# A change to a kernel

A Trainium2 kernel in Tile for eight cores. Each change is traced through the code before it is run; then its result is given, and at the end why.

## The inputs

From the reference program:

~~~python
D_MODEL = 1024
BATCH = 1
SEQ = 128
DEPTH = 1
DEC_BATCH = 1
DEC_SEQ = 512
PAST_LEN = 256
GRID_W = 64
CONV_WIDTH = 512
CONV_K = 3
NA_HEADS = 8
NA_HEAD_DIM = 64
NA_WIDTH = NA_HEADS * NA_HEAD_DIM
WIN_H = 8
WIN_W = 16
COL_BLOCK = 16
COL_BAND = 32
PEER_HEADS = 8
PEER_KEY_DIM = 256
N_KEYS = 128
N_EXPERTS = N_KEYS * N_KEYS
PEER_TOPK = 16
PEER_BLOCK = 128
LN_EPS = 1e-5
NEG_INF = -1e30
ALPHA = (2 * DEPTH) ** 0.25
BETA = (8 * DEPTH) ** -0.25
IN_COLS = 3 * CONV_WIDTH + 3 * NA_WIDTH + 2 * D_MODEL
IN_SPLITS = (CONV_WIDTH, 2 * CONV_WIDTH, 3 * CONV_WIDTH,
             3 * CONV_WIDTH + NA_WIDTH, 3 * CONV_WIDTH + 2 * NA_WIDTH,
             3 * CONV_WIDTH + 3 * NA_WIDTH, 3 * CONV_WIDTH + 3 * NA_WIDTH + D_MODEL)
kernel_name = "hybrid_flow_shortconv_natten_peer_step"
_drawn_inputs = setup_float32
def setup_float32(seed: int = 0) -> dict:
    key = jax.random.key(0)
    ks = jax.random.split(key, 24)
    def nrm(k, shape, s):
        return jax.random.normal(k, shape, jnp.float32) * s
    cache_shape = (DEC_BATCH, DEPTH, PAST_LEN, NA_HEADS, NA_HEAD_DIM)
    return {
        'x_prompt': nrm(ks[0], (BATCH, SEQ, D_MODEL), 1.0),
        'x_sample': nrm(ks[1], (DEC_BATCH, DEC_SEQ, D_MODEL), 1.0),
        'cache_k': nrm(ks[2], cache_shape, 1.0),
        'cache_v': nrm(ks[3], cache_shape, 1.0),
        'c': nrm(ks[4], (DEC_BATCH, D_MODEL), 1.0),
        'c_ctx': nrm(ks[5], (D_MODEL,), 1.0),
        'w_ada': nrm(ks[6], (DEPTH, D_MODEL, 6 * D_MODEL), 0.5 * D_MODEL ** -0.5),
        'b_ada': nrm(ks[7], (DEPTH, 6 * D_MODEL), 0.02),
        'w_in': nrm(ks[8], (DEPTH, D_MODEL, IN_COLS), D_MODEL ** -0.5),
        'conv_w': nrm(ks[9], (DEPTH, CONV_K, CONV_WIDTH), CONV_K ** -0.5),
        'w_conv_out': nrm(ks[10], (DEPTH, CONV_WIDTH, D_MODEL), CONV_WIDTH ** -0.5),
        'w_na_out': nrm(ks[11], (DEPTH, NA_WIDTH, D_MODEL), NA_WIDTH ** -0.5),
        'rpb': nrm(ks[12], (DEPTH, NA_HEADS, 2 * WIN_H - 1, 2 * WIN_W - 1), 0.1),
        'w_o': nrm(ks[13], (DEPTH, D_MODEL, D_MODEL), BETA * D_MODEL ** -0.5),
        'ln1_g': 1.0 + nrm(ks[14], (DEPTH, D_MODEL), 0.02),
        'ln1_b': nrm(ks[15], (DEPTH, D_MODEL), 0.02),
        'w_query': nrm(ks[16], (DEPTH, D_MODEL, PEER_HEADS * PEER_KEY_DIM), D_MODEL ** -0.5),
        'sub_keys': nrm(ks[17], (DEPTH, PEER_HEADS, 2, N_KEYS, PEER_KEY_DIM // 2), (PEER_KEY_DIM // 2) ** -0.5),
        'expert_u': nrm(ks[18], (DEPTH, N_EXPERTS, D_MODEL), D_MODEL ** -0.5),
        'expert_v': nrm(ks[19], (DEPTH, N_EXPERTS, D_MODEL), BETA),
        'ln2_g': 1.0 + nrm(ks[20], (DEPTH, D_MODEL), 0.02),
        'ln2_b': nrm(ks[21], (DEPTH, D_MODEL), 0.02),
    }
def setup_float32(seed=0):
    import zlib
    import numpy as np
    out = dict(_drawn_inputs(seed))
    spreads = {}
    factors = {'cache_k': 7.762, 'cache_v': 6.773, 'rpb': 64.0, 'ln2_g': 8.702, 'ln2_b': 8.108}
    for name, (base, spread) in spreads.items():
        noise = np.random.default_rng([zlib.crc32(name.encode()), seed]).standard_normal(out[name].shape)
        drawn = base * np.exp(spread * noise) if base else spread * noise
        out[name] = __import__('jax').numpy.asarray(drawn.astype(out[name].dtype))
    for name, factor in factors.items():
        out[name] = (out[name] * factor).astype(out[name].dtype)
    return out
def setup_inputs():
    return {k: jnp.asarray(v).astype(jnp.bfloat16) for k, v in setup_float32(0).items()}
~~~

## The kernel

This version passes the check below. Parts that the changes do not touch are left out, as marked.

~~~python
import numpy as np
import ml_dtypes
import concourse.bass as bass
import concourse.tile as tile
from concourse import mybir
BF = mybir.dt.bfloat16
F32 = mybir.dt.float32
U32 = mybir.dt.uint32
OP = mybir.AluOpType
AF = mybir.ActivationFunctionType
AX = mybir.AxisListType
GROUPS = [list(range(8))]
TG = [(0, 32), (32, 80)]
ALPHA = 2.0 ** 0.25
EPS = 1e-5
NEG = -1e30
def input_shard_spec():
    c8 = ("core_a", "core_b", "hbm")
    return {
        "w_ada": (None, None, c8),
        "b_ada": (None, c8),
        "conv_w": (None, None, c8),
# ... lines 23 to 32 left out
def _window_mask():
    qc = np.arange(64)[:, None]
    kc = np.arange(64)[None, :]
    cs = np.clip(qc - 8, 0, 48)
    inw = (kc >= cs) & (kc < cs + 16)
    m = np.where(inw, 0.0, NEG)
    m = m[::-1]
    return np.concatenate([m, m], 0).astype(ml_dtypes.bfloat16)
def kernel(tc, ins, outs):
    nc = tc.nc
    V, S, G, PE, SY = nc.vector, nc.scalar, nc.gpsimd, nc.tensor, nc.sync
# ... lines 44 to 47 left out
    sel_d = nc.inline_tensor(np.tile(np.eye(16), (8, 1)).astype(ml_dtypes.bfloat16))
    rpb_d = nc.dram_tensor("rpb_scratch", (15, 128), BF)
    x_p, x_s = ins["x_prompt"][0], ins["x_sample"][0]
    def exchange(out, src, pattern, kind):
        with tc.collective(replica_groups=GROUPS, shared_outs=[out], sems=1) as cc:
            (recv,) = cc.sems
            inc = cc.remote_dma_broadcast_einops(out, src, remote_sem=recv, **{kind: pattern})
            cc.wait_inc(recv, inc, acquire=[out])
    from contextlib import ExitStack
    with ExitStack() as ctx:
        ctx.enter_context(nc.allow_low_precision(reason="bf16 operands"))
        W = ctx.enter_context(tc.sbuf_pool(name="W", bufs=1))
        psA = ctx.enter_context(tc.psum_pool(name="psA", bufs=2))
        psT = ctx.enter_context(tc.psum_pool(name="psT", bufs=2))
        psG = ctx.enter_context(tc.psum_pool(name="psG", bufs=1))
        def pa():
            return psA.tile([128, 2, 512], F32, tag="A", name="pa")
        def pt(shape, dt=F32):
            return psT.tile(shape, dt, tag="t", name="pt")
        UN = ctx.enter_context(tc.sbuf_pool(name="UN", bufs=6))
        T1 = ctx.enter_context(tc.sbuf_pool(name="T1", bufs=1))
        T2 = ctx.enter_context(tc.sbuf_pool(name="T2", bufs=2))
        ph1 = ExitStack()
        E1 = ph1.enter_context(tc.sbuf_pool(name="E1", bufs=1))
        def after(inst, prev):
            tc.add_manual_dep(inst.ins, prev.ins.name, mybir.DependencyInfo(mybir.DependencyClass.Sync, mybir.DependencyReason.DATA), reason="order loads")
        def order(inst, prev):
            tc.add_manual_dep(inst.ins, prev.ins.name, mybir.DependencyInfo(mybir.DependencyClass.NoSync, mybir.DependencyReason.DATA), reason="issue order")
        gated = []
        tail = {}
        def on(key, inst):
            if key in tail:
                order(inst, tail[key])
            tail[key] = inst
            return inst
        def run(insts):
            on("pe", insts[0])
            tail["pe"] = insts[-1]
        def dv(inst):
            return on("dve", inst)
        def ac(inst):
            return on("act", inst)
        warm = W.tile([128, 1], F32, name="warm")
        V.memset(warm[:], 0.0)
        S.activation(warm[:], warm[:], AF.Tanh)
        cin = E1.tile([128, 2, 8], BF, name="cin")
        SY.dma_start(out=cin[:, 0, :], in_=ins["c_ctx"][:].rearrange("(p k) -> p k", k=8))
        S.dma_start(out=cin[:, 1, :], in_=ins["c"][0].rearrange("(p k) -> p k", k=8))
        wada = E1.tile([128, 8, 768], BF, tag="big16", name="wada")
# ... lines 97 to 100 left out
        rp = E1.tile([15, 128], BF, name="rp")
        V.memset(rp[:], 0.0)
        S.dma_start(out=rp[:, 48:79], in_=ins["rpb"][0, 0])
        bada = E1.tile([1, 768], BF, name="bada")
        SY.dma_start(out=bada[:], in_=ins["b_ada"][:, :])
        S.dma_start(out=rpb_d[:, :], in_=rp[:])
        ident = W.tile([128, 128], BF, name="ident")
        SY.dma_start(out=ident[:], in_=ident_d[:, :])
        xn_ = E1.tile([128, 5, 1024], BF, tag="big10", name="xnat")
        SY.dma_start(out=xn_[:, 0, :], in_=x_p[:, :])
# ... lines 111 to 113 left out
        bias = E1.tile([128, 16, 64], BF, name="bias")
        V.memset(bias[:], 0.0)
        flip = E1.tile([128, 128], BF, name="flip")
        skew = bass.AP(rpb_d, 0, [[1, 64], [128, 15], [1, 64]])
        mask = E1.tile([128, 64], BF, name="mask")
        prm = E1.tile([32, 128], BF, name="prm")
        prc = E1.tile([3, 128], BF, name="prc")
        V.memset(prc[:], 0.0)
        kc_n = E1.tile([128, 2, 64], BF, name="kcn")
        vc_n = E1.tile([128, 2, 64], BF, name="vcn")
        win = E1.tile([128, 8, 5, 128], BF, name="win")
# ... lines 125 to 134 left out
        gated.append(SY.dma_start(out=kc_n[:], in_=ins["cache_k"][0, 0, :, 0, :].rearrange("(c p) d -> p c d", p=128)))
        gated.append(SY.dma_start(out=vc_n[:], in_=ins["cache_v"][0, 0, :, 0, :].rearrange("(c p) d -> p c d", p=128)))
        gated.append(SY.dma_start(out=prc[:, 64:128], in_=ins["conv_w"][0]))
        for n, nm in enumerate(["ln1_g", "ln1_b", "ln2_g", "ln2_b"]):
            gated.append(SY.dma_start(out=prm[8 * n:8 * n + 8, :], in_=ins[nm][0].rearrange("(n p) -> n p", p=128)))
        gated.append(SY.dma_start(out=win[:, :, 3, :], in_=wv[:, :, bass.ds(pid * 128 + 3072, 128)]))
        gated.append(SY.dma_start(out=win[:, :, 4, :], in_=wv[:, :, bass.ds(pid * 128 + 4096, 128)]))
        wcn = E1.tile([128, 8, 128], BF, name="wcn")
        gated.append(SY.dma_start(out=wcn[0:64], in_=ins["w_na_out"][0].rearrange("(r p) c -> p r c", p=64)))
        gated.append(SY.dma_start(out=wcn[64:128], in_=ins["w_conv_out"][0].rearrange("(r p) c -> p r c", p=64)))
        wo = E1.tile([128, 8, 1024], BF, tag="big16", name="wo")
        wo_v = ins["w_o"][0].rearrange("(k p) c -> p k c", p=128)
        woloads = [SY.dma_start(out=wo[:, q, :], in_=wo_v[:, q, :]) for q in range(4)]
        xo = E1.tile([80, 1024], BF, name="xo")
        gated.append(SY.dma_start(out=xo[0:16, :], in_=x_p[bass.ds(pid * 16, 16), :]))
# ... lines 150 to 152 left out
        sk = E1.tile([128, 2, 128], BF, name="sk")
        wq = E1.tile([128, 8, 256], BF, name="wq")
        skload = SY.dma_start(out=sk[:], in_=ins["sub_keys"][0, 0].rearrange("h k d -> k h d"))
        SY.dma_start(out=wq[:], in_=ins["w_query"][0].rearrange("(k p) c -> p k c", p=128))
        sel = W.tile([128, 16], BF, name="sel")
        SY.dma_start(out=sel[:], in_=sel_d[:, :])
        UT = W.tile([128, 8, 2048], BF, name="UT")
        uloads = []
        un_tiles = []
        for q in range(16):
            un = UN.tile([128, 1024], BF, tag="un", name="un")
# ... lines 164 to 167 left out
        ones2 = W.tile([1, 2], BF, name="ones2")
        V.memset(ones2[:], 1.0)
        onesb = W.tile([128, 128], BF, name="onesb")
        V.memset(onesb[:], 1.0 / 1024)
        epst = W.tile([128, 1], F32, name="epst")
        V.memset(epst[:], EPS)
        iot = W.tile([128, 128, 16], BF, name="iot")
        io_a = G.iota(iot[:], pattern=[[1, 128], [0, 16]], base=0, channel_multiplier=0, allow_small_or_imprecise_dtypes=True)
        io16 = W.tile([128, 16, 16], BF, name="io16")
        io_b = G.iota(io16[:], pattern=[[1, 16], [0, 16]], base=0, channel_multiplier=0, allow_small_or_imprecise_dtypes=True)
        cth = E1.tile([128, 2, 8], F32, name="cth")
        S.activation(cth[:], cin[:], AF.Tanh, scale=0.5)
        csl = E1.tile([128, 2, 8], F32, name="csl")
        V.tensor_scalar(csl[:], cth[:], 0.5, 0.5, op0=OP.mult, op1=OP.add)
        csb = E1.tile([128, 2, 8], BF, name="csb")
# ... lines 183 to 189 left out
        mown = E1.tile([128, 12], F32, name="mown")
# ... lines 191 to 193 left out
        mods = W.tile([128, 8, 12], F32, name="mods")
        exchange(mods[:], mown[:], "R p f -> S p R f", "repeat")
        md = mods[:].rearrange("p r (m c) -> p (r m) c", c=2)
        xT = W.tile([128, 8, 640], BF, tag="A0", name="xT")
# ... lines 198 to 205 left out
        pf_ = psG.tile([128, 512], F32, tag="h", name="pfill")
        for i in range(8):
            PE.matmul(pf_[:], ident[:], xn_[:, 4, 0:512], start=True, stop=True)
        sc1p = E1.tile([128, 8, 2], F32, name="sc1p")
        got_mods = V.tensor_scalar_add(sc1p[:], md[:, 8:16, :], 1.0)
        uT = W.tile([128, 8, 768], BF, tag="A1", name="uT")
# ... lines 212 to 220 left out
        SEG = [(1, 0, 0, 128), (0, 0, 128, 512)]
        SEGR = [SEG[1], SEG[0]]
        pj = {}
        def proj(ch, part, ks=range(8)):
            if ch not in pj:
                pj[ch] = pa()
            o, n = [(128, 512), (0, 128)][part]
            run([PE.matmul(pj[ch][:, part, 0:n], win[:, k, ch, :], uT[:, k, o:o + n], start=(k == 0), stop=(k == 7)) for k in ks])
            return pj[ch]
        qx = E1.tile([128, 640], BF, name="qx")
        kb = E1.tile([128, 640], BF, name="kb")
        vc = E1.tile([128, 640], BF, name="vc")
        qT, kT, vT = qx[0:64], kb[0:64], vc[0:64]
        hS = E1.tile([128, 640 + 4], BF, name="hS")
        V.memset(hS[:], 0.0)
        vn = E1.tile([128, 5, 64], BF, name="vn")
        HO = {0: 1, 128: 131, 256: 259}
# ... lines 238 to 244 left out
        cwT = E1.tile([128, 3], F32, name="cwT")
# ... lines 246 to 248 left out
        kcT = E1.tile([64, 256], BF, name="kcT")
# ... lines 250 to 254 left out
        AT = ph1.enter_context(tc.sbuf_pool(name="AT", bufs=2))
        yT = E1.tile([128, 640], BF, name="yT")
        ybig = E1.tile([128, 5120], BF, tag="big10", name="yall")
        yall = [ybig[:, 0:2048].rearrange("p (r n) -> p r n", r=8), ybig[:, 2048:5120].rearrange("p (r n) -> p r n", r=8)]
        CG = [(0, 256), (256, 640)]
        gth = [E1.tile([128, 2, b - a], F32, name=f"gth{g}") for g, (a, b) in enumerate(CG)]
        st = {}
# ... lines 262 to 277 left out
        def a_max(m):
            ap, nk, q0 = st[m]
            mx = AT.tile([128, 1], F32, tag="mx", name="mx")
            dv(V.tensor_reduce(mx[:], ap, axis=AX.XY if nk == 768 else AX.X, op=OP.max, negate=True))
            st[m] = (ap, nk, q0, mx)
        def a_exp(m):
            ap, nk, q0, mx = st[m]
            pr = AT.tile([128, nk], BF, tag=f"pr{nk}", name="pr")
            sm = AT.tile([128, 1], F32, tag="sm", name="sm")
            dst = pr[:].rearrange("p (a b) -> p a b", a=2) if nk == 768 else pr[:]
            ac(S.activation(dst, ap, AF.Exp, bias=mx[:], scale=1.0, accum_out=sm[:]))
            st[m] = (pr, nk // 128, q0, sm)
        def a_turn(m):
            pr, nch, q0, sm = st[m]
            rs = AT.tile([128, 1], F32, tag="rs", name="rs")
            dv(V.reciprocal(rs[:], sm[:]))
            ptr = psG.tile([128, nch, 128], BF, tag="g", name="ptr")
            run([PE.transpose(ptr[:, c, :], pr[:, c * 128:(c + 1) * 128], ident[:]) for c in range(nch)])
            prT = AT.tile([128, nch, 128], BF, tag=f"prT{nch}", name="prT")
            dv(V.tensor_copy(prT[:], ptr[:]))
            st[m] = (prT, nch, q0, rs)
        def a_values(m):
            prT, nch, q0, rs = st[m]
            po = pt([128, 64])
            run([PE.matmul(po[:], prT[:, c, :], vn[:, 0, :] if m < 0 else vn[:, c + 1, :] if c < 4 else vc_n[:, c - 4, :],
                           start=(c == 0), stop=(c == nch - 1)) for c in range(nch)])
            yn = AT.tile([128, 64], BF, tag="yn", name="yn")
            ac(S.mul(yn[:], po[:], rs[:]))
            st[m] = (yn, q0)
        def a_out(m):
            yn, q0 = st[m]
            py = pt([64, 128], BF)
            run([PE.transpose(py[:], yn[:], ident[:])])
            ac(S.copy(yT[0:64, q0:q0 + 128], py[:]))
        def gate_mm(g, i, ks=range(8)):
            a, b = CG[g]
            if g == 0:
                if i == 0 and 0 in ks:
                    st["g"] = psG.tile([128, 2, 256], F32, tag="h", name="pgate")
                p = st["g"][:, i]
            else:
                pg = psG.tile([128, 384], F32, tag="h", name="pgate")
                p = pg[:]
            run([PE.matmul(p, win[:, k, 3 + i, :], uT[:, k, a:b], start=(k == 0), stop=(k == 7)) for k in ks])
            st["g", g, i] = p
        def gate_act(g, i):
            if g == 0:
                ac(S.activation(gth[g][:], st["g"][:], AF.Tanh, scale=0.5))
            else:
                ac(S.activation(gth[g][:, i], st["g", g, i], AF.Tanh, scale=0.5))
        def conv(g):
            if g == 0:
                pcw = pt([128, 2, 128])
                run([PE.matmul(pcw[:, c], dg[64:128, i, :], hS[64:128, HO[128 * c] - 1 + i:HO[128 * c] - 1 + i + 128], start=(i == 0), stop=(i == 2))
                     for c in range(2) for i in range(3)])
            else:
                pcw = psG.tile([128, 384], F32, tag="h", name="pcw")
                run([PE.matmul(pcw[:], dg[64:128, i, :], hS[64:128, HO[256] - 1 + i:HO[256] - 1 + i + 384], start=(i == 0), stop=(i == 2)) for i in range(3)])
            a, b = CG[g]
            src = pcw[64:128].rearrange("p c n -> p (c n)") if g == 0 else pcw[64:128]
            dv(V.tensor_tensor(yT[64:128, a:b], src, kb[64:128, a:b], op=OP.mult))
        dg = E1.tile([128, 3, 128], BF, name="dg")
        proj(2, 0, range(4))
# ... lines 341 to 344 left out
        for i in range(3):
            dv(V.tensor_scalar(dg[64:128, i, :], ident[64:128, :], cwT[64:128, i:i + 1], None, op0=OP.mult))
        a_max(-1)
        a_max(0)
# ... lines 349 to 379 left out
        prmT = W.tile([128, 32], F32, name="prmT")
        def cmap(name, base):
            t = (W if name == "ga2m" else E1).tile([128, 8, 80], BF, name=name)
            for c, (a, b) in enumerate([(0, 16), (16, 80)]):
                on("pool", G.tensor_copy(t[:, :, a:b], base(c).unsqueeze(2).to_broadcast([128, 8, b - a])))
            return t
        ga1h = W.tile([128, 8, 2], F32, name="ga1h")
        V.tensor_scalar(ga1h[:], md[:, 16:24, :], 0.5, None, op0=OP.mult)
        a2 = W.tile([128, 8, 2], F32, name="a2")
        b2 = W.tile([128, 8, 2], F32, name="b2")
        V.tensor_scalar_add(a2[:], md[:, 32:40, :], 1.0)
        lg = prmT[:, 0:8].unsqueeze(2).to_broadcast([128, 8, 2])
        lb = prmT[:, 8:16].unsqueeze(2).to_broadcast([128, 8, 2])
        ga1m = cmap("ga1m", lambda c: ga1h[:, :, c])
        ga2m = cmap("ga2m", lambda c: md[:, 40:48, c])
        gate_mm(0, 1, range(3, 8))
        gate_act(0, 0)
        a_max(2)
        a_turn(1)
        a_exp(2)
        gate_mm(1, 0)
        dv(V.tensor_copy(prmT[:], pp[:]))
        dv(V.tensor_tensor(b2[:], a2[:], lb, op=OP.mult))
        dv(V.tensor_tensor(b2[:], b2[:], md[:, 24:32, :], op=OP.add))
        dv(V.tensor_tensor(a2[:], a2[:], lg, op=OP.mult))
        a_scores(3)
        a_values(1)
# ... lines 407 to 409 left out
        a_exp(3)
        gate_act(1, 0)
        un_n = [0]
        def utrans():
            i = un_n[0]
            un_n[0] += 1
            p = psG.tile([128, 8, 128], BF, tag="gh"[i % 2], name="pu")
            run([PE.transpose(p[:, k, :], un_tiles[i][:, k * 128:(k + 1) * 128], ident[:]) for k in range(8)])
            ac(S.copy(UT[:, :, i * 128:(i + 1) * 128], p[:]))
        mr = []
        def merge(g):
            a, b = CG[g]
            n = b - a
            p = pa()
            mm = []
            for r in range(8):
                mm.append(PE.matmul(p[:, 1, 0:n], wcn[0:64, r, :], yall[g][0:64, r, :], start=(r == 0), stop=(r == 7)))
                mm.append(PE.matmul(p[:, 0, 0:n], wcn[64:128, r, :], yall[g][64:128, r, :], start=(r == 0), stop=(r == 7)))
            run(mm)
            mm_ = E1.tile([128, 2, 384], F32, tag="f1", name="mm_")
            for i in range(2):
                dv(V.scalar_tensor_tensor(mm_[:, i, 0:n], gth[g][:, i], 1.0, p[:, i, 0:n], op0=OP.add, op1=OP.mult))
            mt = E1.tile([128, 8, n // 8], BF, name=f"mt{g}")
            dv(V.tensor_tensor(mt[:].rearrange("p r (t s) -> p t r s", s=16), mm_[:, 0, 0:n].rearrange("p (t r s) -> p t r s", r=8, s=16),
                               mm_[:, 1, 0:n].rearrange("p (t r s) -> p t r s", r=8, s=16), op=OP.add))
            mr.append(E1.tile([128, 8, n // 8], BF, name=f"mr{g}"))
            exchange(mr[g][:], mt[:], "R p S f -> S p R f", "rearrange")
        def ones_sum(xin, ncol):
            ps = pt([128, ncol])
            run([PE.matmul(ps[:], onesb[:], xin[:, n, :], start=(n == 0), stop=(n == 7)) for n in range(8)])
            return ps
        def ln_centre(pool, xin, pmn, ncol, tag):
            xc = pool.tile([128, 8, ncol], BF, tag=tag + "xc", name="lnxc")
            dv(V.tensor_tensor(xc[:], xin, pmn[:].unsqueeze(1).to_broadcast([128, 8, ncol]), op=OP.subtract))
            sq = (D2 if pool is not W else E1).tile([128, 8, ncol], BF, tag=tag + "sq", name="lnsq")
            dv(V.tensor_tensor(sq[:], xc[:], xc[:], op=OP.mult))
            return xc, sq
        def ln_rstd(pool, pvr, ncol, tag):
            sd = pool.tile([128, ncol], F32, tag=tag + "sd", name="lnsd")
            ac(S.activation(sd[:], pvr[:], AF.Sqrt, bias=epst[:], scale=1.0))
            dv(V.reciprocal(sd[:], sd[:]))
            return sd
        x1b = {}
        l1 = {}
        u2g = []
        def wo_mm(g):
            a, b = TG[g]
            n_ = b - a
            p = pt([128, 8, n_])
            run([PE.matmul(p[:, n, :], wo[:, r, n * 128:(n + 1) * 128], mr[g][:, r, :], start=(r == 0 and n == 0), stop=(r == 7), skip_group_check=True) for r in range(8) for n in range(8)])
            l1[g] = p
        def l_sum(g):
            a, b = TG[g]
            n_ = b - a
            x1 = E1.tile([128, 8, n_], F32, name=f"x1_{g}")
            x1b[g] = E1.tile([128, 8, n_], BF, name=f"x1b{g}")
            dv(V.tensor_tensor(x1[:], l1[g][:], ga1m[:, :, a:b], op=OP.mult))
            dv(V.scalar_tensor_tensor(x1b[g][:].rearrange("p a b -> p (a b)"), xoT[g][:].rearrange("p a b -> p (a b)"), ALPHA,
                                      x1[:].rearrange("p a b -> p (a b)"), op0=OP.mult, op1=OP.add))
        def l_mean(g):
            a, b = TG[g]
            l1[g] = ones_sum(x1b[g], b - a)
        def l_centre(g):
            a, b = TG[g]
            xc, sq = ln_centre(W, x1b[g][:], l1[g], b - a, f"l1{g}")
            t1 = E1.tile([128, 8, b - a], BF, name=f"t1_{g}")
            l1[g] = (xc, t1, sq)
        def l_var(g):
            a, b = TG[g]
            xc, t1, sq = l1[g]
            dv(V.tensor_tensor(t1[:], xc[:], a2m[:, :, a:b], op=OP.mult))
            l1[g] = (xc, t1, ones_sum(sq, b - a))
        def l_root(g):
            a, b = TG[g]
            xc, t1, pvr = l1[g]
            sd = W.tile([128, b - a], F32, name=f"sd{g}")
            ac(S.activation(sd[:], pvr[:], AF.Sqrt, bias=epst[:], scale=1.0))
            l1[g] = (xc, sd, t1)
        def l_fin(g):
            a, b = TG[g]
            xc, sd, t1 = l1[g]
            dv(V.reciprocal(sd[:], sd[:]))
            uf = E1.tile([128, 8, b - a], BF, name=f"uf_{g}")
            dv(V.tensor_tensor(uf[:], t1[:], sd[:].unsqueeze(1).to_broadcast([128, 8, b - a]), op=OP.mult))
            uo = E1.tile([128, 8, b - a], BF, name=f"u2o_{g}")
            dv(V.tensor_tensor(uo[:], uf[:], b2m[:, :, a:b], op=OP.add))
            ug = W.tile([128, 8, 8, b - a], BF, tag=f"u2T{g}", name=f"u2T_{g}")
            exchange(ug[:].rearrange("p r k s -> p r (k s)"), uo[:].rearrange("p k s -> p (k s)"), "R p f -> S p R f", "repeat")
            u2g.append(ug)
        merge(0)
        for q in range(4):
            after(uloads[q], tail["dve"])
        a2m = cmap("a2m", lambda c: a2[:, :, c])
        b2m = cmap("b2m", lambda c: b2[:, :, c])
# ... lines 504 to 507 left out
        xoT = [E1.tile([128, 8, b - a], BF, name=f"xoT{g}") for g, (a, b) in enumerate(TG)]
        px = pt([128, 8, 80], BF)
        run([PE.transpose(px[:, k, :], xo[:, k * 128:(k + 1) * 128], ident[0:80, 0:80]) for k in range(8)])
        for g, (a, b) in enumerate(TG):
            dv(V.tensor_copy(xoT[g][:], px[:, :, a:b]))
        a_values(3)
        a_out(3)
        exchange(yall[1], yT[:, 256:640], "R p f -> S p R f", "repeat")
        ac(S.activation(warm[:], yT[:, 512:513], AF.Sqrt, bias=epst[:], scale=0.0))
        skT = E1.tile([128, 2, 128], BF, name="skT")
        ps = pt([128, 2, 128], BF)
        run([PE.transpose(ps[:, h, :], sk[:, h, :], ident[:]) for h in range(2)])
        ac(S.copy(skT[:], ps[:]))
        wqT = E1.tile([128, 2, 8, 128], BF, name="wqT")
        for h in range(2):
            p = psG.tile([128, 8, 128], BF, tag="gh"[h], name="pw")
            run([PE.transpose(p[:, k, :], wq[:, k, h * 128:(h + 1) * 128], ident[:]) for k in range(8)])
            ac(S.copy(wqT[:, h], p[:]))
        wqk = W.tile([128, 8, 256], BF, name="wqk")
        def fuse_query(k2):
            p = psG.tile([128, 2, 256], F32, tag="gh"[k2 % 2], name="pf")
            run([PE.matmul(p[:, kk, h * 128:(h + 1) * 128], wqT[:, h, 2 * k2 + kk, :], skT[:, h, :], start=True, stop=True)
                 for kk in range(2) for h in range(2)])
            ac(S.copy(wqk[:, 2 * k2:2 * k2 + 2, :], p[:]))
        wo_mm(0)
        l_sum(0)
        l_mean(0)
        l_centre(0)
        fuse_query(0)
        l_var(0)
        l_root(0)
        l_fin(0)
        for q in (4, 5):
            after(uloads[q], tail["dve"])
        fuse_query(1)
        ac(S.activation(warm[:], l1[0][1][:, 0:1], AF.Gelu))
        fuse_query(2)
        fuse_query(3)
        utrans()
        utrans()
        gate_mm(1, 1)
        gate_act(1, 1)
        utrans()
        tk = {}
        def scores(t):
            us = T1.tile([128, 8, 8, 16], BF, tag="us", name="us")
            gi = 0 if t < 2 else 1
            o = 16 * t - TG[gi][0]
            src = u2g[gi][:, :, :, o:o + 16].rearrange("p r k s -> p k r s")
            if t < 2:
                dv(V.tensor_copy(us[:], src))
            else:
                ac(S.copy(us[:], src))
            p = pt([128, 256])
            run([PE.matmul(p[:], us[:, k].rearrange("p r s -> p (r s)"), wqk[:, k, :], start=(k == 0), stop=(k == 7)) for k in range(8)])
            sc = T2.tile([128, 256], F32, tag="sc", name="sc")
            ac(S.copy(sc[:], p[:]))
            tk[t] = sc
        tks = {}
        def topk_a(t):
            sc = tk[t]
            vv = T2.tile([128, 2, 16], F32, tag="vv", name="vv")
            ix = T2.tile([128, 2, 16], U32, tag="ix", name="ix")
            s2 = T1.tile([128, 256], F32, tag="s2", name="s2")
            for h in range(2):
                sp, sq = sc[:, h * 128:(h + 1) * 128], s2[:, h * 128:(h + 1) * 128]
                dv(V.max(vv[:, h, 0:8], sp))
                dv(V.max_index(ix[:, h, 0:8], vv[:, h, 0:8], sp))
                dv(V.match_replace(sq, vv[:, h, 0:8], sp, -3e38))
                dv(V.max(vv[:, h, 8:16], sq))
                dv(V.max_index(ix[:, h, 8:16], vv[:, h, 8:16], sq))
            ixf = T2.tile([128, 2, 16], BF, tag="ixf", name="ixf")
            cd = T1.tile([128, 16, 16], F32, tag="cd", name="cd")
            dv(V.tensor_tensor(cd[:], vv[:, 0, :].unsqueeze(2).to_broadcast([128, 16, 16]),
                               vv[:, 1, :].unsqueeze(1).to_broadcast([128, 16, 16]), op=OP.add))
            dv(V.tensor_copy(ixf[:], ix[:]))
            tks[t] = (cd, ixf)
        def topk_b(t):
            cd, ixf = tks[t]
            cdf = cd[:].rearrange("p a b -> p (a b)")
            tv = T2.tile([128, 16], F32, tag="tv", name="tv")
            px_ = T2.tile([128, 16], U32, tag="px", name="px_")
            c2 = T1.tile([128, 256], F32, tag="s2", name="c2")
            dv(V.max(tv[:, 0:8], cdf))
            dv(V.max_index(px_[:, 0:8], tv[:, 0:8], cdf))
            dv(V.match_replace(c2[:], tv[:, 0:8], cdf, -3e38))
            dv(V.max(tv[:, 8:16], c2[:]))
            zz = T2.tile([128, 16], F32, tag="zz", name="zz")
            dv(V.tensor_scalar(zz[:], tv[:], tv[:, 0:1], None, op0=OP.subtract))
            dv(V.max_index(px_[:, 8:16], tv[:, 8:16], c2[:]))
            ac(S.activation(zz[:], zz[:], AF.Tanh, scale=0.5))
            tks[t] = (px_, ixf, zz)
        def topk_c(t):
            px_, ixf, zz = tks[t]
            ab = T2.tile([128, 2, 16], U32, tag="ab", name="ab")
            dv(V.tensor_single_scalar(ab[:, 0, :], px_[:], 4, op=OP.logical_shift_right))
            dv(V.tensor_single_scalar(ab[:, 1, :], px_[:], 15, op=OP.bitwise_and))
            abf = T2.tile([128, 2, 16], BF, tag="abf", name="abf")
            dv(V.tensor_copy(abf[:], ab[:]))
            ijg = T2.tile([128, 3, 16], BF, tag="ijg", name="ijg")
            eq = T1.tile([128, 2, 16, 16], BF, tag="eq", name="eq")
            for h in range(2):
                dv(V.tensor_tensor(eq[:, h], io16[:], abf[:, h, :].unsqueeze(1).to_broadcast([128, 16, 16]), op=OP.is_equal))
            dv(V.tensor_tensor(eq[:], eq[:], ixf[:].unsqueeze(3).to_broadcast([128, 2, 16, 16]), op=OP.mult))
            dv(V.tensor_reduce(ijg[:, 0:2, :], eq[:].rearrange("p h a k -> p h k a"), axis=AX.X, op=OP.add))
            dn = T2.tile([128, 16], F32, tag="dn", name="dn")
            dv(V.tensor_scalar(dn[:], zz[:], -1.0, 1.0, op0=OP.mult, op1=OP.add))
            dv(V.reciprocal(dn[:], dn[:]))
            sm = T2.tile([128, 1], F32, tag="gsm", name="gsm")
            dv(V.scalar_tensor_tensor(dn[:], zz[:], 1.0, dn[:], op0=OP.add, op1=OP.mult, accum_out=sm[:]))
            dv(V.reciprocal(sm[:], sm[:]))
            dv(V.tensor_scalar(ijg[:, 2, :], dn[:], sm[:], None, op0=OP.mult))
            tk[t] = ijg
        A = [W.tile([128, 16, 8, b - a], BF, tag=f"A{g}", name=f"A{g}") for g, (a, b) in enumerate(TG)]
        def dense(gi, i2, vgate=()):
            a, b = TG[gi]
            n = 8 * (b - a)
            p = pa()
            mm = []
            for j in range(2):
                i = 2 * i2 + j
                for k in range(8):
                    mm.append(PE.matmul(p[:, j, 0:n], UT[:, k, i * 128:(i + 1) * 128], u2g[gi][:, :, k, :], start=(k == 0), stop=(k == 7)))
            run(mm)
            for q in vgate:
                after(q[0], mm[q[1]])
            ac(S.activation(A[gi][:, 2 * i2:2 * i2 + 2], p[:, :, 0:n].rearrange("p i (r s) -> p i r s", r=8), AF.Gelu))
        kvo = W.tile([128, 2, 64], BF, name="kvo")
        pk2 = pt([128, 64], BF)
        run([PE.transpose(pk2[:], kT[:, 0:128], ident[0:64, 0:64])])
        dv(V.tensor_copy(kvo[:, 0, :], pk2[:]))
        dv(V.tensor_copy(kvo[:, 1, :], vn[:, 0, :]))
        rc = {}
        ob = {}
        gts = {}
        def send(t):
            ijg = tk[t]
            pj = pt([16, 3, 128], BF)
            run([PE.transpose(pj[:, c, :], ijg[:, c, :], ident[:]) for c in range(3)])
            snd = T2.tile([16, 3, 128], BF, tag="snd", name="snd")
            ac(S.copy(snd[:], pj[:]))
            rc[t] = T1.tile([128, 3, 16], BF, name=f"rcv{t}")
            exchange(rc[t][:], snd[:], "R l c (S s) -> S (R l) c s", "rearrange")
        scores(0)
        scores(1)
        topk_a(0)
        dense(0, 0)
        merge(1)
        topk_b(0)
        utrans()
        utrans()
        dense(0, 1)
        topk_c(0)
        wo_mm(1)
        l_sum(1)
        utrans()
        utrans()
        l_mean(1)
        topk_a(1)
        send(0)
        dense(0, 2)
        l_centre(1)
        utrans()
        utrans()
        topk_b(1)
        l_var(1)
        l_root(1)
        dense(0, 3)
        l_fin(1)
        ph1.close()
        E2 = ctx.enter_context(tc.sbuf_pool(name="E2", bufs=1, reuse_waits="tile"))
        D2 = ctx.enter_context(tc.sbuf_pool(name="D2", bufs=2, reuse_waits="tile"))
        GT = ctx.enter_context(tc.sbuf_pool(name="GT", bufs=4, reuse_waits="tile"))
        VV = E2.tile([128, 16, 1024], BF, name="VV")
        vloads = [SY.dma_start(out=VV[:, q, :], in_=ins["expert_v"][0, q * 128:(q + 1) * 128, :]) for q in range(16)]
        def vg(n):
            return [(vloads[2 * n], 0), (vloads[2 * n + 1], 8)]
        def onehot(t):
            rcv = rc[t]
            oj = D2.tile([128, 128, 16], BF, tag="oj", name="oj")
            dv(V.tensor_tensor(oj[:], iot[:], rcv[:, 1, :].unsqueeze(1).to_broadcast([128, 128, 16]), op=OP.is_equal))
            oi = D2.tile([128, 128, 16], BF, tag="oi", name="oi")
            dv(V.tensor_tensor(oi[:], iot[:], rcv[:, 0, :].unsqueeze(1).to_broadcast([128, 128, 16]), op=OP.is_equal))
            dv(V.tensor_tensor(oi[:], oi[:], rcv[:, 2, :].unsqueeze(1).to_broadcast([128, 128, 16]), op=OP.mult))
            ob[t] = (oj, oi)
        gsb = {}
        def gates(t, half):
            oj, oi = ob[t]
            if half == 0:
                gsb[t] = D2.tile([128, 8, 16, 16], BF, tag="gs", name="gs")
            gs = gsb[t]
            for q in (2 * half, 2 * half + 1):
                p = psG.tile([128, 4, 128], F32, tag="gh"[q % 2], name="pg")
                mm = []
                for s4 in range(4):
                    s = q * 4 + s4
                    mm.append(PE.matmul(p[:, s4, :], oj[:, :, s], oi[:, :, s], start=True, stop=True))
                run(mm)
                ac(S.copy(gs[:, :, :, 4 * q:4 * q + 4].rearrange("p r i s -> p s (r i)"), p[:]))
            if half:
                gts[t] = GT.tile([128, 8, 16, 16], BF, tag="gt", name=f"gt{t}")
                exchange(gts[t][:].rearrange("p r i s -> p r (i s)"), gs[:].rearrange("p r i s -> p r (i s)"), "R p S f -> S p R f", "rearrange")
        def weight(t):
            gi = 0 if t < 2 else 1
            o = 16 * t - TG[gi][0]
            pm_ = D2.tile([128, 16, 8, 16], BF, tag="P", name="P")
            dv(V.tensor_tensor(pm_[:], A[gi][:, :, :, o:o + 16], gts[t][:].rearrange("p r i s -> p i r s"), op=OP.mult))
            tk[t] = pm_
        yrs = {}
        def combine(t, hooks):
            pm_ = tk[t]
            py = pa()
            n = 0
            mm = []
            for hf in range(2):
                for i in range(16):
                    if n in hooks:
                        if mm:
                            run(mm)
                            mm = []
                        hooks[n]()
                    mm.append(PE.matmul(py[:, hf, :], pm_[:, i].rearrange("p r s -> p (r s)"), VV[:, i, hf * 512:(hf + 1) * 512], start=(i == 0), stop=(i == 15)))
                    n += 1
            run(mm)
            ys = D2.tile([128, 1024], BF, tag="ys", name="ys")
            ac(S.copy(ys[:, 0:512], py[:, 0, :]))
            if t == 4:
                dv(V.tensor_copy(ys[:, 512:1024], py[:, 1, :]))
            else:
                ac(S.copy(ys[:, 512:1024], py[:, 1, :]))
            yr = D2.tile([128, 1024], BF, tag="yr", name="yr")
            exchange(yr[:], ys[:], "R (S s) d -> S (R s) d", "rearrange")
            yrs[t] = yr
        fin = {}
        osA = E2.tile([16, 3, 1024], BF, name="osA")
        osB = E2.tile([16, 2, 1024], BF, name="osB")
        def f_sum(t):
            pyt = pt([128, 8, 16])
            run([PE.matmul(pyt[:, n, :], yrs[t][:, n * 128:(n + 1) * 128], sel[:], start=True, stop=True) for n in range(8)])
            z = D2.tile([128, 8, 16], F32, tag="z", name="z")
            ts_ = slice(16 * t, 16 * t + 16)
            dv(V.tensor_tensor(z[:], pyt[:], ga2m[:, :, ts_], op=OP.mult))
            zb = D2.tile([128, 8, 16], BF, tag="zb", name="zb")
            dv(V.tensor_tensor(zb[:], z[:], rb[:, :, ts_], op=OP.add))
            fin[t] = zb
        def f_mean(t):
            fin[t] = ln_centre(D2, fin[t][:], ones_sum(fin[t], 16), 16, "l2")
        def f_var(t):
            xc, sq = fin[t]
            pvr = ones_sum(sq, 16)
            xo2 = D2.tile([128, 8, 16], F32, tag="xo2", name="xo2")
            dv(V.tensor_tensor(xo2[:], xc[:], prmT[:, 16:24].unsqueeze(2).to_broadcast([128, 8, 16]), op=OP.mult))
            sd = ln_rstd(D2, pvr, 16, "l2")
            dv(V.tensor_tensor(xo2[:], xo2[:], sd[:].unsqueeze(1).to_broadcast([128, 8, 16]), op=OP.mult))
            o = D2.tile([128, 8, 16], BF, tag="ob", name="ob")
            dv(V.tensor_tensor(o[:], xo2[:], prmT[:, 24:32].unsqueeze(2).to_broadcast([128, 8, 16]), op=OP.add))
            fin[t] = o
        def f_rows(t):
            os_, slot = (osA, t) if t < 3 else (osB, t - 3)
            pob = pt([16, 8, 128], BF)
            run([PE.transpose(pob[:, n, :], fin[t][:, n, :], ident[:]) for n in range(8)])
            ac(S.copy(os_[:, slot, 0:512], pob[:, 0:4, :].rearrange("p a b -> p (a b)")))
            dv(V.tensor_copy(os_[:, slot, 512:1024], pob[:, 4:8, :].rearrange("p a b -> p (a b)")))
        def deliver(oa, os_, ts):
            exchange(oa, os_, "R s d -> S (R s) d", "repeat")
            for n, t in enumerate(ts):
                if t == 0:
                    dst = outs[0][0]
                else:
                    dst = outs[1][0].rearrange("(t p) d -> t p d", t=4)[t - 1]
                SY.dma_start(out=dst, in_=oa[:, n * 1024:(n + 1) * 1024])
        utrans()
        topk_c(1)
        utrans()
        dense(0, 4)
        utrans()
        send(1)
        utrans()
        onehot(0)
        dense(0, 5, vg(0))
        utrans()
        utrans()
        scores(2)
        topk_a(2)
        dense(0, 6, vg(1))
        gates(0, 0)
        gates(0, 1)
        utrans()
        dense(0, 7, vg(2))
        topk_b(2)
        scores(3)
        topk_c(2)
        dense(1, 0, vg(3))
        send(2)
        onehot(1)
        topk_a(3)
        dense(1, 1, vg(4))
        gates(1, 0)
        gates(1, 1)
        topk_b(3)
        dense(1, 2, vg(5))
        topk_c(3)
        weight(0)
        scores(4)
        onehot(2)
        dense(1, 3, vg(6))
        send(3)
        topk_a(4)
        dense(1, 4, vg(7))
        gates(2, 0)
        gates(2, 1)
        topk_b(4)
        dense(1, 5)
        topk_c(4)
        weight(1)
        kva = W.tile([128, 8, 128], BF, name="kva")
        exchange(kva[:], kvo[:].rearrange("p a d -> p (a d)"), "R p f -> S p R f", "repeat")
        SY.dma_start(out=outs[2][0, 0], in_=kva[:, :, 0:64])
        SY.dma_start(out=outs[3][0, 0], in_=kva[:, :, 64:128])
        dense(1, 6)
        send(4)
        onehot(3)
        rb = W.tile([128, 8, 80], F32, name="rb")
        la = W.tile([128, 16], F32, name="la")
        dv(V.tensor_scalar(la[:], prmT[:, 0:16], ALPHA, None, op0=OP.mult))
        for gi, (a, b) in enumerate(TG):
            xc, sd = l1[gi][:2]
            r_ = G.tensor_tensor(rb[:, :, a:b], xc[:], sd[:].unsqueeze(1).to_broadcast([128, 8, b - a]), op=OP.mult)
            after(r_, tail["pe"])
        G.tensor_tensor(rb[:], rb[:], la[:, 0:8].unsqueeze(2).to_broadcast([128, 8, 80]), op=OP.mult)
        G.tensor_tensor(rb[:], rb[:], la[:, 8:16].unsqueeze(2).to_broadcast([128, 8, 80]), op=OP.add)
        dense(1, 7)
        gates(3, 0)
        gates(3, 1)
        onehot(4)
        ac(S.activation(warm[:], A[1][:, 15, 0, 47:48], AF.Sqrt, bias=epst[:], scale=0.0))
        combine(0, {16: lambda: gates(4, 0), 24: lambda: gates(4, 1)})
        oaB = W.tile([128, 2, 1024], BF, tag="u2T0", name="oaB")
        for t in range(1, 5):
            weight(t + 1) if t < 4 else None
            combine(t, {16: lambda: f_sum(t - 1), 20: lambda: f_mean(t - 1), 24: lambda: f_var(t - 1), 31: lambda: f_rows(t - 1)})
            if t == 3:
                oaA = W.tile([128, 3, 1024], BF, tag="u2T1", name="oaA")
# ... lines 851 to 858 left out
~~~

## The check

Each version is built for the chip and then run in the instruction-level simulator with its race detector on. The run must end, and the outputs must be finite and agree with the reference within bounds. A version can fail by a data race, a semaphore race, a deadlock, NaN or inf, wrong values, a read of memory that it has not written, or a refusal by the build. The simulator fills memory that was never written with NaN and refuses most reads of bytes that still belong to an earlier tile. Tile gives a tile its slot at its first write; tiles of one tag take their slots in the order in which the code first writes them, while other ready work may be reordered; a deadlock over slots is found when the kernel is built. The race detector takes semaphore waits and drains, with what follows from them, as order. Queue order serves between TensorE's matmuls and transposes, except in the row-tile case below; on another engine it does not order a compute instruction's write after an earlier compute instruction's read, whatever the distance. It also counts as data races, when nothing orders them, two engines on one PSUM bank and 32-partition quadrant, reads included; two matmuls from different row tiles of one tiling mode into one bank and quadrant; and two Pool instructions in which different Q7 cores both read or both write the same 16 partitions, the cores being counted from each operand's start partition. A wait on an engine's compute instruction covers its earlier compute instructions. Most reads of SBUF or PSUM bytes last written under another tensor's name are refused, padding included.

## Change 1, to the kernel above

~~~diff
--- before.py
+++ after.py
@@ -316,8 +316,10 @@
                     st["g"] = psG.tile([128, 2, 256], F32, tag="h", name="pgate")
                 p = st["g"][:, i]
             else:
-                pg = psG.tile([128, 384], F32, tag="h", name="pgate")
-                p = pg[:]
+                if 0 in ks:
+                    pg = psG.tile([128, 384], F32, tag="h", name="pgate")
+                    st["g", g, i] = pg[:]
+                p = st["g", g, i]
             run([PE.matmul(p, win[:, k, 3 + i, :], uT[:, k, a:b], start=(k == 0), stop=(k == 7)) for k in ks])
             st["g", g, i] = p
         def gate_act(g, i):
@@ -410,14 +412,18 @@
         a_exp(3)
         gate_act(1, 0)
         un_n = [0]
-        def utrans():
+        def utrans(dve=False):
             i = un_n[0]
             un_n[0] += 1
-            p = psG.tile([128, 8, 128], BF, tag="gh"[i % 2], name="pu")
+            p = psG.tile([128, 8, 128], BF, tag="hg"[i % 2], name="pu")
             run([PE.transpose(p[:, k, :], un_tiles[i][:, k * 128:(k + 1) * 128], ident[:]) for k in range(8)])
-            ac(S.copy(UT[:, :, i * 128:(i + 1) * 128], p[:]))
+            if dve:
+                dv(V.tensor_copy(UT[:, :, i * 128:(i + 1) * 128], p[:]))
+            else:
+                ac(S.copy(UT[:, :, i * 128:(i + 1) * 128], p[:]))
         mr = []
-        def merge(g):
+        pmg = {}
+        def merge_mm(g):
             a, b = CG[g]
             n = b - a
             p = pa()
@@ -426,6 +432,11 @@
                 mm.append(PE.matmul(p[:, 1, 0:n], wcn[0:64, r, :], yall[g][0:64, r, :], start=(r == 0), stop=(r == 7)))
                 mm.append(PE.matmul(p[:, 0, 0:n], wcn[64:128, r, :], yall[g][64:128, r, :], start=(r == 0), stop=(r == 7)))
             run(mm)
+            pmg[g] = p
+        def merge(g):
+            a, b = CG[g]
+            n = b - a
+            p = pmg[g]
             mm_ = E1.tile([128, 2, 384], F32, tag="f1", name="mm_")
             for i in range(2):
                 dv(V.scalar_tensor_tensor(mm_[:, i, 0:n], gth[g][:, i], 1.0, p[:, i, 0:n], op0=OP.add, op1=OP.mult))
@@ -496,8 +507,9 @@
             ug = W.tile([128, 8, 8, b - a], BF, tag=f"u2T{g}", name=f"u2T_{g}")
             exchange(ug[:].rearrange("p r k s -> p r (k s)"), uo[:].rearrange("p k s -> p (k s)"), "R p f -> S p R f", "repeat")
             u2g.append(ug)
+        merge_mm(0)
         merge(0)
-        for q in range(4):
+        for q in range(6):
             after(uloads[q], tail["dve"])
         a2m = cmap("a2m", lambda c: a2[:, :, c])
         b2m = cmap("b2m", lambda c: b2[:, :, c])
@@ -511,55 +523,53 @@
         for g, (a, b) in enumerate(TG):
             dv(V.tensor_copy(xoT[g][:], px[:, :, a:b]))
         a_values(3)
+        gate_mm(1, 1, range(0, 2))
         a_out(3)
         exchange(yall[1], yT[:, 256:640], "R p f -> S p R f", "repeat")
-        ac(S.activation(warm[:], yT[:, 512:513], AF.Sqrt, bias=epst[:], scale=0.0))
         skT = E1.tile([128, 2, 128], BF, name="skT")
         ps = pt([128, 2, 128], BF)
         run([PE.transpose(ps[:, h, :], sk[:, h, :], ident[:]) for h in range(2)])
         ac(S.copy(skT[:], ps[:]))
         wqT = E1.tile([128, 2, 8, 128], BF, name="wqT")
-        for h in range(2):
-            p = psG.tile([128, 8, 128], BF, tag="gh"[h], name="pw")
+        def turn_query(h):
+            p = psG.tile([128, 8, 128], BF, tag="g", name="pw")
             run([PE.transpose(p[:, k, :], wq[:, k, h * 128:(h + 1) * 128], ident[:]) for k in range(8)])
             ac(S.copy(wqT[:, h], p[:]))
         wqk = W.tile([128, 8, 256], BF, name="wqk")
         def fuse_query(k2):
-            p = psG.tile([128, 2, 256], F32, tag="gh"[k2 % 2], name="pf")
+            p = psG.tile([128, 2, 256], F32, tag="g", name="pf")
             run([PE.matmul(p[:, kk, h * 128:(h + 1) * 128], wqT[:, h, 2 * k2 + kk, :], skT[:, h, :], start=True, stop=True)
                  for kk in range(2) for h in range(2)])
             ac(S.copy(wqk[:, 2 * k2:2 * k2 + 2, :], p[:]))
+        turn_query(0)
         wo_mm(0)
+        turn_query(1)
+        ac(S.activation(warm[:], yT[:, 512:513], AF.Sqrt, bias=epst[:], scale=0.0))
+        gate_mm(1, 1, range(2, 4))
         l_sum(0)
         l_mean(0)
+        gate_mm(1, 1, range(4, 7))
         l_centre(0)
-        fuse_query(0)
         l_var(0)
         l_root(0)
         l_fin(0)
-        for q in (4, 5):
-            after(uloads[q], tail["dve"])
+        ac(S.activation(warm[:], l1[0][1][:, 0:1], AF.Gelu))
+        gate_mm(1, 1, range(7, 8))
+        gate_act(1, 1)
+        fuse_query(0)
         fuse_query(1)
-        ac(S.activation(warm[:], l1[0][1][:, 0:1], AF.Gelu))
+        utrans(True)
         fuse_query(2)
         fuse_query(3)
-        utrans()
-        utrans()
-        gate_mm(1, 1)
-        gate_act(1, 1)
-        utrans()
+        merge_mm(1)
+        utrans(True)
+        utrans(True)
         tk = {}
         def scores(t):
-            us = T1.tile([128, 8, 8, 16], BF, tag="us", name="us")
             gi = 0 if t < 2 else 1
             o = 16 * t - TG[gi][0]
-            src = u2g[gi][:, :, :, o:o + 16].rearrange("p r k s -> p k r s")
-            if t < 2:
-                dv(V.tensor_copy(us[:], src))
-            else:
-                ac(S.copy(us[:], src))
             p = pt([128, 256])
-            run([PE.matmul(p[:], us[:, k].rearrange("p r s -> p (r s)"), wqk[:, k, :], start=(k == 0), stop=(k == 7)) for k in range(8)])
+            run([PE.matmul(p[:], u2g[gi][:, :, k, o:o + 16], wqk[:, k, :], start=(k == 0), stop=(k == 7)) for k in range(8)])
             sc = T2.tile([128, 256], F32, tag="sc", name="sc")
             ac(S.copy(sc[:], p[:]))
             tk[t] = sc
@@ -595,10 +605,10 @@
             zz = T2.tile([128, 16], F32, tag="zz", name="zz")
             dv(V.tensor_scalar(zz[:], tv[:], tv[:, 0:1], None, op0=OP.subtract))
             dv(V.max_index(px_[:, 8:16], tv[:, 8:16], c2[:]))
-            ac(S.activation(zz[:], zz[:], AF.Tanh, scale=0.5))
             tks[t] = (px_, ixf, zz)
         def topk_c(t):
             px_, ixf, zz = tks[t]
+            ac(S.activation(zz[:], zz[:], AF.Tanh, scale=0.5))
             ab = T2.tile([128, 2, 16], U32, tag="ab", name="ab")
             dv(V.tensor_single_scalar(ab[:, 0, :], px_[:], 4, op=OP.logical_shift_right))
             dv(V.tensor_single_scalar(ab[:, 1, :], px_[:], 15, op=OP.bitwise_and))
@@ -632,11 +642,6 @@
             for q in vgate:
                 after(q[0], mm[q[1]])
             ac(S.activation(A[gi][:, 2 * i2:2 * i2 + 2], p[:, :, 0:n].rearrange("p i (r s) -> p i r s", r=8), AF.Gelu))
-        kvo = W.tile([128, 2, 64], BF, name="kvo")
-        pk2 = pt([128, 64], BF)
-        run([PE.transpose(pk2[:], kT[:, 0:128], ident[0:64, 0:64])])
-        dv(V.tensor_copy(kvo[:, 0, :], pk2[:]))
-        dv(V.tensor_copy(kvo[:, 1, :], vn[:, 0, :]))
         rc = {}
         ob = {}
         gts = {}
@@ -649,30 +654,30 @@
             rc[t] = T1.tile([128, 3, 16], BF, name=f"rcv{t}")
             exchange(rc[t][:], snd[:], "R l c (S s) -> S (R l) c s", "rearrange")
         scores(0)
+        merge(1)
+        dense(0, 0)
         scores(1)
         topk_a(0)
-        dense(0, 0)
-        merge(1)
-        topk_b(0)
-        utrans()
         utrans()
         dense(0, 1)
-        topk_c(0)
         wo_mm(1)
         l_sum(1)
         utrans()
         utrans()
+        topk_b(0)
+        dense(0, 2)
         l_mean(1)
-        topk_a(1)
-        send(0)
-        dense(0, 2)
+        topk_c(0)
         l_centre(1)
         utrans()
         utrans()
-        topk_b(1)
+        dense(0, 3)
         l_var(1)
         l_root(1)
-        dense(0, 3)
+        send(0)
+        utrans()
+        utrans()
+        topk_a(1)
         l_fin(1)
         ph1.close()
         E2 = ctx.enter_context(tc.sbuf_pool(name="E2", bufs=1, reuse_waits="tile"))
@@ -776,72 +781,75 @@
                 else:
                     dst = outs[1][0].rearrange("(t p) d -> t p d", t=4)[t - 1]
                 SY.dma_start(out=dst, in_=oa[:, n * 1024:(n + 1) * 1024])
+        dense(0, 4)
+        topk_b(1)
+        utrans()
         utrans()
         topk_c(1)
-        utrans()
-        dense(0, 4)
-        utrans()
+        dense(0, 5, vg(0))
+        onehot(0)
         send(1)
-        utrans()
-        onehot(0)
-        dense(0, 5, vg(0))
-        utrans()
-        utrans()
         scores(2)
+        utrans()
+        utrans()
+        dense(0, 6, vg(1))
+        utrans()
         topk_a(2)
-        dense(0, 6, vg(1))
         gates(0, 0)
+        dense(0, 7, vg(2))
         gates(0, 1)
-        utrans()
-        dense(0, 7, vg(2))
         topk_b(2)
         scores(3)
+        dense(1, 0, vg(3))
         topk_c(2)
-        dense(1, 0, vg(3))
-        send(2)
         onehot(1)
         topk_a(3)
         dense(1, 1, vg(4))
+        send(2)
         gates(1, 0)
-        gates(1, 1)
         topk_b(3)
         dense(1, 2, vg(5))
+        gates(1, 1)
         topk_c(3)
         weight(0)
         scores(4)
-        onehot(2)
         dense(1, 3, vg(6))
         send(3)
+        onehot(2)
         topk_a(4)
         dense(1, 4, vg(7))
         gates(2, 0)
-        gates(2, 1)
         topk_b(4)
         dense(1, 5)
+        gates(2, 1)
         topk_c(4)
         weight(1)
-        kva = W.tile([128, 8, 128], BF, name="kva")
-        exchange(kva[:], kvo[:].rearrange("p a d -> p (a d)"), "R p f -> S p R f", "repeat")
-        SY.dma_start(out=outs[2][0, 0], in_=kva[:, :, 0:64])
-        SY.dma_start(out=outs[3][0, 0], in_=kva[:, :, 64:128])
+        onehot(3)
         dense(1, 6)
         send(4)
-        onehot(3)
+        gates(3, 0)
+        dense(1, 7)
+        gates(3, 1)
+        ac(S.activation(warm[:], A[1][:, 15, 0, 47:48], AF.Sqrt, bias=epst[:], scale=0.0))
+        onehot(4)
+        kvo = W.tile([128, 2, 64], BF, name="kvo")
+        pk2 = pt([128, 64], BF)
+        run([PE.transpose(pk2[:], kT[:, 0:128], ident[0:64, 0:64])])
+        dv(V.tensor_copy(kvo[:, 0, :], pk2[:]))
+        dv(V.tensor_copy(kvo[:, 1, :], vn[:, 0, :]))
+        kva = W.tile([128, 8, 128], BF, name="kva")
         rb = W.tile([128, 8, 80], F32, name="rb")
         la = W.tile([128, 16], F32, name="la")
         dv(V.tensor_scalar(la[:], prmT[:, 0:16], ALPHA, None, op0=OP.mult))
         for gi, (a, b) in enumerate(TG):
             xc, sd = l1[gi][:2]
-            r_ = G.tensor_tensor(rb[:, :, a:b], xc[:], sd[:].unsqueeze(1).to_broadcast([128, 8, b - a]), op=OP.mult)
-            after(r_, tail["pe"])
-        G.tensor_tensor(rb[:], rb[:], la[:, 0:8].unsqueeze(2).to_broadcast([128, 8, 80]), op=OP.mult)
-        G.tensor_tensor(rb[:], rb[:], la[:, 8:16].unsqueeze(2).to_broadcast([128, 8, 80]), op=OP.add)
-        dense(1, 7)
-        gates(3, 0)
-        gates(3, 1)
-        onehot(4)
-        ac(S.activation(warm[:], A[1][:, 15, 0, 47:48], AF.Sqrt, bias=epst[:], scale=0.0))
+            dv(V.tensor_tensor(rb[:, :, a:b], xc[:], sd[:].unsqueeze(1).to_broadcast([128, 8, b - a]), op=OP.mult))
+        dv(V.tensor_tensor(rb[:], rb[:], la[:, 0:8].unsqueeze(2).to_broadcast([128, 8, 80]), op=OP.mult))
+        dv(V.tensor_tensor(rb[:], rb[:], la[:, 8:16].unsqueeze(2).to_broadcast([128, 8, 80]), op=OP.add))
         combine(0, {16: lambda: gates(4, 0), 24: lambda: gates(4, 1)})
+        exchange(kva[:], kvo[:].rearrange("p a d -> p (a d)"), "R p f -> S p R f", "repeat")
+        SY.dma_start(out=outs[2][0, 0], in_=kva[:, :, 0:64])
+        SY.dma_start(out=outs[3][0, 0], in_=kva[:, :, 64:128])
         oaB = W.tile([128, 2, 1024], BF, tag="u2T0", name="oaB")
         for t in range(1, 5):
             weight(t + 1) if t < 4 else None
~~~

### Trace

1. Hunks in diff order.
 - `gate_mm`: the g=1 psG tile, tag "h", is made only when `0 in ks` and is kept in `st`.
 - `utrans`: tag order becomes "hg"[i%2], with an optional DVE copy.
 - `merge`: split into `merge_mm` (one psA tile, kept in `pmg`) and `merge`.
 - The `uloads` gate widens from 4 to 6.
 - Query hunk: `gate_mm(1, 1)` in four pieces, `turn_query` and `fuse_query` on tag "g", Sqrt warm moved, three `utrans(True)`, `us` removed from `scores`.
 - The Tanh moves from `topk_b` to `topk_c`.
 - `kvo` block removed from before `ph1.close()`.
 - Middle schedule and tail schedule: `utrans`, `topk`, `dense`, `send`, `onehot`, `gates` reordered; `kvo` and its reads reappear in the tail; `rb` moves from Pool to DVE; the kva exchange follows `combine(0)`.

2. Split gate: does the "h" slot stay held safely? `gate_mm(1, 1, range(0, 2))` has 0 in ks, so the tile is made there; `range(2, 4)`, `range(4, 7)` and `range(7, 8)` fetch the same `st["g", g, i]`. start fires at k=0 and stop at k=7. Between them `turn_query` and `fuse_query` use "g", and the first `utrans(True)` (i=0, "h") comes after `gate_act(1, 1)`. The tile is 384*4 = 1536 bytes, in its own bank. On trn2 `first_mm` clears bits only in its own bank, as the Trainium skill's PSUM page says, so matmuls in other banks leave the partial sum intact. `gate_mm(1, 0)` uses the default range(8) and still makes its own tile. Nothing stalls here.

3. psG tags in the query hunk. `turn_query(0)` and `turn_query(1)`, then `fuse_query(0..3)`, all use "g", each evacuated by an ACT copy that precedes the next use in the chain. `utrans` 0, 1, 2 take h, g, h with DVE copies. [128,8,128] bf16 is 2048 bytes, one bank. The DVE write goes to UT in SBUF from PSUM, which is legal.

4. psA: is `merge_mm(1)` a slot trap? Its `pa()` tile is read by `merge(1)`, which comes before `dense(0, 0)`; only `scores(0)` lies between, on `pt`. One of two slots is held, so no cycle forms.

5. `scores` without `us`: `u2g[gi][:, :, :k...]` is written `u2g[gi][:, :, k, o:o + 16]`, giving [128, 8, 16], 128 columns in (r, s) order. For t=0, o=0; for t=2, o=0 in group 1; for t=4, o=32, ending at 48. The element order equals the removed rearrange "p k r s" flattened. Values agree.

6. Tanh in `topk_c`: `zz` is T2 with bufs=2, and each `topk_c(t)` precedes `topk_b(t+1)`: `topk_c(0)` precedes `topk_b(1)`, and `topk_c(3)` precedes `topk_b(4)`. Input and order hold.

7. Does every column of UT still get written? `utrans` i writes `UT[:, :, i * 128:(i + 1) * 128]`, and `dense(gi, i2)` reads blocks 2*i2 and 2*i2+1. Calls in the old code: 3 after the queries, then 2, 2, 2 before the close, then 7 in the tail: 16, matching the 16 `un` tiles of `range(16)`.
 New code: 3 with True, one before `dense(0, 1)` (a removed line left one of two), two after `l_sum(1)`, two after `l_centre(1)`, two after `send(0)`: 10. Tail: two around `topk_b(1)`/`topk_c(1)`, two after `scores(2)`, one after `dense(0, 6, vg(1))`: 5. The total is 15.

8. By hand: `dense(0, 0)` needs blocks 0,1 with 3 written; `dense(0, 1)` needs 2,3 with 4; `dense(0, 2)` needs 4,5 with 6; `dense(0, 3)` needs 6,7 with 8; `dense(0, 4)` needs 8,9 with 10; `dense(0, 5)` needs 10,11 with 12; `dense(0, 6)` needs 12,13 with 14; `dense(0, 7, vg(2))` needs 14,15 with 15. Block 15, UT columns 1920 to 2047, has no writer. The old `utrans()` before `dense(0, 7, vg(2))` is removed and the tail adds too few.

9. Could left-out lines supply the sixteenth call? The lines after `def utrans` that are left out are unchanged, and the passing version already made 16 printed calls on a counter indexing tiles from `range(16)`; a hidden seventeenth would index past the list. UT is a W tile with bufs=1 and a printed sole writer. So `dense(0, 7)` reads bytes never written, on every schedule, and `dense(1, 7)` does so again.

10. `kvo` after the close: `kT` is `kb[0:64]` and `vn` is an E1 tile; `ph1.close()` ends E1, and E2, D2 and GT open afterwards. The late `PE.transpose(pk2[:], kT[:, 0:128], ...)` follows `dense(1, 7)` and `onehot(4)`. New tiles sum roughly to VV 32 KiB, osA and osB 10, D2 about 44 and GT 16, enough to cover a pool like E1. The release waits for these late readers; if `onehot(0)` lies over `kb`, the transpose waits behind `gates(0, 0)`, which waits for `onehot(0)`: a cycle. Exact offsets are not worked out here, so whether this occurs stays open.

11. Remaining places. `rb` on DVE reads W tiles `xc`, `sd`, `la`, all fp32 or bf16 in SBUF, and is written before `f_sum`. The kva exchange follows both `kvo` writes. The uloads 4 and 5 gate moves earlier on `tail["dve"]` after `merge(0)`, with no wait added on a later instruction. The Gelu warm reads `l1[0][1]`, the `sd` tile, after `l_fin(0)`.

12. Ranking. The missing sixteenth `utrans` is certain on every schedule once the program runs: `dense(0, 7)` takes weights from UT columns that nothing wrote. The late `kT`/`vn` read points to a possible build-time cycle. The likeliest first failure is a read of unwritten bytes.

Verdict before the run: it reads memory that it has not written, or goes out of bounds (chance of passing: 3 in 100).

### Result

The version was refused by the build.

~~~text
AssertionError: matmul: the stationary operand (lhsT) lowers to [[2048, 128], [256, 8], [1, 16]], which must be a [K, M] pattern with exactly one free dimension (got 3 dims including the partition dim); slice or rearrange lhsT so its free dims merge (the compiler back end: "RHS AP can only have one free dimension")
~~~

## Trying a fix

The build refuses a stationary operand `[[2048, 128], [256, 8], [1, 16]]`: the partition dimension and two free ones. In `u2g[gi][:, :, k, o:o + 16]` for group 0, a row is 8*8*32 = 2048 elements, `r` steps 8*32 = 256 and `s` steps 1. Sixteen elements do not reach 256, so the dimensions cannot merge; group 1 (384) fails alike. The change removed `us`, which packed them to 128 contiguous columns. Step 5 checked only element order. The repair must supply packing; restoring `us` leaves the exchange layout and `dense` alone. Two other faults need mending: steps 7 to 9 count 15 `utrans` calls, leaving block 15 unwritten, and step 10 finds `kT` and `vn` read after `ph1.close()`. The sixteenth call goes before `dense(0, 7, vg(2))`, the `kvo` copies before the close.

~~~diff
--- before.py
+++ after.py
@@ -569,6 +569,12 @@
             gi = 0 if t < 2 else 1
             o = 16 * t - TG[gi][0]
+            us = T1.tile([128, 8, 8, 16], BF, tag="us", name="us")
+            src = u2g[gi][:, :, :, o:o + 16].rearrange("p r k s -> p k r s")
+            if t < 2:
+                dv(V.tensor_copy(us[:], src))
+            else:
+                ac(S.copy(us[:], src))
             p = pt([128, 256])
-            run([PE.matmul(p[:], u2g[gi][:, :, k, o:o + 16], wqk[:, k, :], start=(k == 0), stop=(k == 7)) for k in range(8)])
+            run([PE.matmul(p[:], us[:, k].rearrange("p r s -> p (r s)"), wqk[:, k, :], start=(k == 0), stop=(k == 7)) for k in range(8)])
             sc = T2.tile([128, 256], F32, tag="sc", name="sc")
             ac(S.copy(sc[:], p[:]))
@@ -680,4 +686,9 @@
         topk_a(1)
         l_fin(1)
+        kvo = W.tile([128, 2, 64], BF, name="kvo")
+        pk2 = pt([128, 64], BF)
+        run([PE.transpose(pk2[:], kT[:, 0:128], ident[0:64, 0:64])])
+        dv(V.tensor_copy(kvo[:, 0, :], pk2[:]))
+        dv(V.tensor_copy(kvo[:, 1, :], vn[:, 0, :]))
         ph1.close()
         E2 = ctx.enter_context(tc.sbuf_pool(name="E2", bufs=1, reuse_waits="tile"))
@@ -796,4 +807,5 @@
         utrans()
         topk_a(2)
+        utrans()
         gates(0, 0)
         dense(0, 7, vg(2))
@@ -833,9 +845,4 @@
         ac(S.activation(warm[:], A[1][:, 15, 0, 47:48], AF.Sqrt, bias=epst[:], scale=0.0))
         onehot(4)
-        kvo = W.tile([128, 2, 64], BF, name="kvo")
-        pk2 = pt([128, 64], BF)
-        run([PE.transpose(pk2[:], kT[:, 0:128], ident[0:64, 0:64])])
-        dv(V.tensor_copy(kvo[:, 0, :], pk2[:]))
-        dv(V.tensor_copy(kvo[:, 1, :], vn[:, 0, :]))
         kva = W.tile([128, 8, 128], BF, name="kva")
         rb = W.tile([128, 8, 80], F32, name="rb")
~~~

Each `us[:, k]` merges to 128 contiguous columns, the form that passed before. The sixteenth `utrans` fills UT columns 1920 to 2047, and the `kvo` reads end before the pool closes. `us` takes back 2 KiB per partition, which the passing version also held. The single `us` slot adds a wait in `scores(1)` on the matmuls of `scores(0)`, without a cycle. The remaining risk is a slot cycle or release order in the new schedule, or in left-out lines; passing is likelier than not. Chance of passing: 77 in 100.

The patched version passed the check.

The pass confirms that the restored packing is accepted and that the three edits together suffice; they were not run on a chip. The patch cures the fault. It gives up the direct feed from `u2g`, with one `us` slot that makes `scores(1)` wait for the matmuls of `scores(0)`, and the late place of the `kvo` copies. No run tested the sixteenth `utrans()` or the moved `kvo` block alone.

## Why change 1 failed

The build's message gives the rule: a stationary operand is `[K, M]` with exactly one free dimension. Two free dims with counts above 1 merge only where the outer step equals the inner count times the inner step. Before the change `us`, `[128, 8, 8, 16]`, met this, since its r step is 16. `dense` also slices `u2g`, but as the moving operand, which the message does not restrict.

On a chip. The build refuses this version, so no program exists and nothing reaches a chip.

The trace in hindsight. Step 5 went wrong. It checked that `u2g[gi][:, :, k, o:o + 16]` (also given there in a garbled form) yields 128 columns in the right order, closed with "Values agree", and did not ask whether a stationary operand may carry two free dims. The removed line merged `us` with "p (r s)", and `combine` does the same with `pm_[:, i]`, both hints at the rule.

Step 12 therefore ranked a run-time read first, although `scores(0)` is refused while the program is being built.

Two smaller slips change no conclusion. Step 2 puts `fuse_query` between k=0 and k=7 of the split gate, but all four calls follow `gate_act(1, 1)`; of the two names only `turn_query` has calls there. Step 4 says that only `scores(0)` lies between `merge_mm(1)` and `merge(1)`, but two `utrans(True)` calls lie there too; they use psG, not psA.

Steps 7 to 9 count correctly: 10 calls before the close and 5 in the tail make 15. The patched version adds the sixteenth before `gates(0, 0)`, and moves the `kT` and `vn` reads of step 10 before `ph1.close()`. No version that built lacked either repair, so what each fault would have done was not shown.

To carry over. When a change removes a staging copy and feeds a slice straight to a matmul as lhsT, work out the slice's steps from the tile's shape and check that its free dims merge into one; correct element order is not enough.
